# Start the first-quarter gate scatter one panel earlier, with the gate split, spread and index waits done per token tile

A Trainium2 kernel in raw Bass, reviewed for correctness before it was run.

## The reference

~~~python
import jax, jax.numpy as jnp
from jax import lax
import numpy as np
D_MODEL = 1024
BATCH = 1
SEQ = 256
DEPTH = 2
N_MIXERS = 2
CONV_WIDTH = 3
MLA_HEADS = 8
Q_LORA = 384
KV_LORA = 256
QK_NOPE = 128
QK_ROPE = 64
QK_HEAD = QK_NOPE + QK_ROPE
V_HEAD = 128
ROPE_THETA = 10000.0
ATTN_BLOCK = 128
PEER_HEADS = 8
PEER_KEYS = 128
PEER_EXPERTS = PEER_KEYS * PEER_KEYS
PEER_DKEY = 256
PEER_HALF = PEER_DKEY // 2
PEER_TOPK = 16
PEER_CHUNK = 128
NORM_EPS = 1e-6
kernel_name = "hybrid_shortconv_mla_peer_adaln"
def rms_norm(x, g):
    xf = x.astype(jnp.float32)
    y = xf * lax.rsqrt(jnp.mean(xf * xf, axis=-1, keepdims=True) + NORM_EPS)
    return (y * g.astype(jnp.float32)).astype(x.dtype)
def modulate(x, g, shift, scale):
    return rms_norm(x, g) * (1 + scale[:, None, :]) + shift[:, None, :]
def short_conv_mixer(h, w_in, w_conv, w_out):
    b_gate, c_gate, v = jnp.split(h @ w_in, 3, axis=-1)
    u = c_gate * v
    conv = lax.conv_general_dilated(
        u, w_conv[:, None, :].astype(u.dtype), window_strides=(1,),
        padding=[(CONV_WIDTH - 1, 0)], dimension_numbers=("NWC", "WIO", "NWC"),
        feature_group_count=D_MODEL)
    return (b_gate * conv) @ w_out
def apply_rope(x, cos, sin):
    half = x.shape[-1] // 2
    x1, x2 = x[..., :half], x[..., half:]
    return jnp.concatenate([x1 * cos - x2 * sin, x1 * sin + x2 * cos], axis=-1)
def mla_mixer(h, positions, w_in, q_a_g, kv_a_g, w_qb, w_kvb, q_g, k_g, w_out):
    B, S, _ = h.shape
    q_lat, kv_lat, k_rope = jnp.split(h @ w_in, [Q_LORA, Q_LORA + KV_LORA], axis=-1)
    q = (rms_norm(q_lat, q_a_g) @ w_qb).reshape(B, S, MLA_HEADS, QK_HEAD)
    kv = (rms_norm(kv_lat, kv_a_g) @ w_kvb).reshape(B, S, MLA_HEADS, QK_NOPE + V_HEAD)
    k_nope, v = kv[..., :QK_NOPE], kv[..., QK_NOPE:]
    k = jnp.concatenate(
        [k_nope, jnp.broadcast_to(k_rope[:, :, None, :], (B, S, MLA_HEADS, QK_ROPE))], axis=-1)
    q = rms_norm(q, q_g)
    k = rms_norm(k, k_g)
    inv_freq = ROPE_THETA ** (-jnp.arange(0, QK_ROPE, 2, dtype=jnp.float32) / QK_ROPE)
    ang = positions[..., None].astype(jnp.float32) * inv_freq
    cos = jnp.cos(ang)[:, :, None, :].astype(h.dtype)
    sin = jnp.sin(ang)[:, :, None, :].astype(h.dtype)
    q = jnp.concatenate([q[..., :QK_NOPE], apply_rope(q[..., QK_NOPE:], cos, sin)], axis=-1)
    k = jnp.concatenate([k[..., :QK_NOPE], apply_rope(k[..., QK_NOPE:], cos, sin)], axis=-1)
    scale = QK_HEAD ** -0.5
    outs = []
    for start in range(0, S, ATTN_BLOCK):
        end = start + ATTN_BLOCK
        s = jnp.einsum("bqhd,bkhd->bhqk", q[:, start:end], k[:, :end]).astype(jnp.float32) * scale
        mask = (start + jnp.arange(ATTN_BLOCK))[:, None] >= jnp.arange(end)[None, :]
        p = jax.nn.softmax(jnp.where(mask, s, -jnp.inf), axis=-1).astype(v.dtype)
        outs.append(jnp.einsum("bhqk,bkhd->bqhd", p, v[:, :end]))
    o = jnp.concatenate(outs, axis=1).reshape(B, S, MLA_HEADS * V_HEAD)
    return o @ w_out
def peer_mixer(h, w_q, subkeys, u_tab, v_tab):
    B, S, D = h.shape
    tokens = h.reshape(-1, PEER_CHUNK, D)
    def chunk_fn(xc):
        C = xc.shape[0]
        q = (xc @ w_q).reshape(C, PEER_HEADS, 2, PEER_HALF)
        s = jnp.einsum("chpd,hpnd->chpn", q, subkeys).astype(jnp.float32)
        top_s, top_i = lax.top_k(s, PEER_TOPK)
        cand = top_s[:, :, 0, :, None] + top_s[:, :, 1, None, :]
        best_s, best_pos = lax.top_k(cand.reshape(C, PEER_HEADS, PEER_TOPK * PEER_TOPK), PEER_TOPK)
        ia = jnp.take_along_axis(top_i[:, :, 0], best_pos // PEER_TOPK, axis=-1)
        ib = jnp.take_along_axis(top_i[:, :, 1], best_pos % PEER_TOPK, axis=-1)
        expert = ia * PEER_KEYS + ib
        g = jax.nn.softmax(best_s, axis=-1).astype(xc.dtype)
        act = jax.nn.gelu(jnp.einsum("chkd,cd->chk", u_tab[expert], xc), approximate=False) * g
        return jnp.einsum("chk,chkd->cd", act, v_tab[expert])
    return lax.map(chunk_fn, tokens).reshape(B, S, D)
def setup_inputs(seed: int = 0) -> dict:
    key = jax.random.key(seed)
    ks = jax.random.split(key, 24)
    f32 = jnp.float32
    n_conv = (DEPTH + N_MIXERS - 1) // N_MIXERS
    n_mla = DEPTH // N_MIXERS
    D = D_MODEL
    def nrm(k, shape, std):
        return jax.random.normal(k, shape, f32) * std
    def gain(k, shape):
        return 1.0 + 0.02 * jax.random.normal(k, shape, f32)
    x = jax.random.normal(ks[0], (BATCH, SEQ, D), f32)
    c = jax.random.normal(ks[1], (BATCH, D), f32)
    positions = jnp.broadcast_to(jnp.arange(SEQ, dtype=jnp.int32)[None, :], (BATCH, SEQ))
    return {
        "x": x,
        "c": c,
        "positions": positions,
        "tok_norm": gain(ks[2], (DEPTH, D)),
        "ch_norm": gain(ks[3], (DEPTH, D)),
        "ada_w": nrm(ks[4], (DEPTH, D, 6 * D), 0.5 * D ** -0.5),
        "ada_b": nrm(ks[5], (DEPTH, 6 * D), 0.02),
        "conv_in_w": nrm(ks[6], (n_conv, D, 3 * D), D ** -0.5),
        "conv_w": nrm(ks[7], (n_conv, CONV_WIDTH, D), CONV_WIDTH ** -0.5),
        "conv_out_w": nrm(ks[8], (n_conv, D, D), D ** -0.5),
        "mla_in_w": nrm(ks[9], (n_mla, D, Q_LORA + KV_LORA + QK_ROPE), D ** -0.5),
        "q_a_norm": gain(ks[10], (n_mla, Q_LORA)),
        "kv_a_norm": gain(ks[11], (n_mla, KV_LORA)),
        "q_b_w": nrm(ks[12], (n_mla, Q_LORA, MLA_HEADS * QK_HEAD), Q_LORA ** -0.5),
        "kv_b_w": nrm(ks[13], (n_mla, KV_LORA, MLA_HEADS * (QK_NOPE + V_HEAD)), KV_LORA ** -0.5),
        "q_norm": gain(ks[14], (n_mla, QK_HEAD)),
        "k_norm": gain(ks[15], (n_mla, QK_HEAD)),
        "mla_out_w": nrm(ks[16], (n_mla, MLA_HEADS * V_HEAD, D), (MLA_HEADS * V_HEAD) ** -0.5),
        "peer_q_w": nrm(ks[17], (DEPTH, D, PEER_HEADS * PEER_DKEY), D ** -0.5),
        "peer_subkeys": nrm(ks[18], (DEPTH, PEER_HEADS, 2, PEER_KEYS, PEER_HALF), PEER_HALF ** -0.5),
        "peer_u": nrm(ks[19], (DEPTH, PEER_EXPERTS, D), D ** -0.5),
        "peer_v": nrm(ks[20], (DEPTH, PEER_EXPERTS, D), 0.5),
    }
def reference(x, c, positions, tok_norm, ch_norm, ada_w, ada_b, conv_in_w, conv_w, conv_out_w,
              mla_in_w, q_a_norm, kv_a_norm, q_b_w, kv_b_w, q_norm, k_norm, mla_out_w,
              peer_q_w, peer_subkeys, peer_u, peer_v):
    c_act = jax.nn.silu(c)
    for i in range(DEPTH):
        mod = c_act @ ada_w[i] + ada_b[i]
        sh1, sc1, g1, sh2, sc2, g2 = jnp.split(mod, 6, axis=-1)
        h = modulate(x, tok_norm[i], sh1, sc1)
        j = i // N_MIXERS
        if i % N_MIXERS == 0:
            y = short_conv_mixer(h, conv_in_w[j], conv_w[j], conv_out_w[j])
        else:
            y = mla_mixer(h, positions, mla_in_w[j], q_a_norm[j], kv_a_norm[j], q_b_w[j],
                          kv_b_w[j], q_norm[j], k_norm[j], mla_out_w[j])
        x = x + g1[:, None, :] * y
        h = modulate(x, ch_norm[i], sh2, sc2)
        x = x + g2[:, None, :] * peer_mixer(h, peer_q_w[i], peer_subkeys[i], peer_u[i], peer_v[i])
    return x
_drawn_inputs = setup_inputs
def setup_inputs(seed=0):
    import zlib
    import numpy as np
    out = dict(_drawn_inputs(seed))
    spreads = {}
    factors = {'tok_norm': 3.017,
     'ch_norm': 19.67,
     'q_a_norm': 8.0,
     'kv_a_norm': 8.0,
     'q_norm': 8.0,
     'k_norm': 8.0}
    for name, (base, spread) in spreads.items():
        noise = np.random.default_rng([zlib.crc32(name.encode()), seed]).standard_normal(out[name].shape)
        drawn = base * np.exp(spread * noise) if base else spread * noise
        out[name] = __import__('jax').numpy.asarray(drawn.astype(out[name].dtype))
    for name, factor in factors.items():
        out[name] = (out[name] * factor).astype(out[name].dtype)
    return out
~~~

## The kernel before

This version passed the check below.

Parts that the change does not touch are left out, as marked.

~~~python
from contextlib import ExitStack
import numpy as np
import concourse.bass as bass
from concourse import mybir
F32 = mybir.dt.float32
F32R = mybir.dt.float32r
BF16 = mybir.dt.bfloat16
F16 = mybir.dt.float16
U32 = mybir.dt.uint32
I32 = mybir.dt.int32
ALU = mybir.AluOpType
ACT = mybir.ActivationFunctionType
AX = mybir.AxisListType
P = 128
D = 1024
KB = D // P
T = 256
TT = T // P
HEADS = 8
Q_LORA, KV_LORA, ROPE, NOPE, VH = 384, 256, 64, 128, 128
HALF_ROPE = ROPE // 2
QB, KVB = Q_LORA // P, KV_LORA // P
KEYS, TOPK = 128, 16
PAIRS = 2 * HEADS
SEL = HEADS * TOPK
EPS = 1e-6
QK_HEAD = NOPE + ROPE
RAW = 4
HI, LO = 4, 2
HI_LEAD = HI - 1
ADA = 6
ADA_FIRST = 40
QUART = KEYS // 4
AHEAD = QUART
GT = 16
DUP = 4
AFTER = (1, 2, 3, 5, 6, 7)
SEARCH = [p for h in range(HEADS) for p in [("q", 2 * h), ("q", 2 * h + 1)] + ([("u", AFTER.index(h))] if h in AFTER else [])]
EARLY = len(AFTER)
POOL_AHEAD = 6
EXP_AFTER = 5
TURN = (11, 13)
SCATTER = 14
FIRST = KEYS // 8
def groups_after(j):
    n = AHEAD - EARLY - SCATTER
    return range((j - SCATTER) * FIRST // n, (j - SCATTER + 1) * FIRST // n)
QUAD = 4
CANDS = 64
CAND_ROWS = ((0, 0, 1, 16), (16, 1, 3, 8), (40, 4, 4, 4), (56, 8, 8, 1))
G_SCALE = 2.0 ** 14
NEG = -3.0e38
C_ID, C_ONE, C_MASK = 0, 128, 256
C_HEAD = 640
C_GROUP = C_HEAD + 15
C_FIRST = C_GROUP + 12
C_SPREAD = C_FIRST + 8
C_FREQ = C_SPREAD + 2 * P
C_N = C_FREQ + 1
V_TOK, V_CH, V_ADAB, V_CONV, V_QA, V_KVA, V_QN, V_KN = 0, 16, 32, 128, 152, 155, 157, 160
V_N = 164
STAGES = [("conv_in", 24), ("conv_out", 8), ("sel0", 22), ("ahead0", 26), ("mix0", 192), ("last0", 32),
          ("mla_in", 7), ("v_b", 2), ("k_b", 4), ("q_b", 6), ("mla_out", 8),
          ("sel1", 22), ("ahead1", 26), ("mix1", 192), ("last1", 32)]
# ... lines 65 to 73 left out
WIDTHS = {BASE["q_b"] + _j: 2 * Q_LORA for _j in range(6)} | {BASE["k_b"] + _j: 2 * KV_LORA for _j in range(4)}
MLA_ORDER = (3, 4, 5, 6, 0, 1, 2)
PAIRS_IN_ORDER = ("conv_in", "conv_out", "sel0", "mla_in", "mla_out", "sel1")
QB_ORDER = (4, 5, 0, 1, 2, 3)
TWO_PI = 2.0 * np.pi
# ... lines 79 to 82 left out
ROUND = 12582912.0
def program(nc, xT_in, c_in, pos_in, vec_in, con_in, ada_in, pan_in, key_in, iota_in, u_in, v_in, out):
    ctx = ExitStack()
    with ctx:
        def sb(name, shape, dt=F32):
            return ctx.enter_context(nc.sbuf_tensor(name, shape, dt))
        def sem(name):
            return ctx.enter_context(nc.semaphore(name))
# ... lines 91 to 182 left out
        banks = lambda b, n: ctx.enter_context(nc.psum_tensor(f"bank{b}", [P, n * 512], F32))
# ... lines 184 to 186 left out
        PAN = ps[0:2]
        STAT = ps[2]
        SC = ps[3:5]
        TR = ps[5:7]
        OV = ps[7]
        YB = ps[2:6]
        GB = ps[6:8]
        BC = (SC[0], SC[1], STAT, SC[0], SC[1])
        angle_a, angle_b = OV[:, 0:T], OV[:, T:2 * T]
        q_lat = [ps[5][:, 0:T], ps[6][:, 0:T], ps[5][:, T:2 * T]]
        VB = [ps[b] for b in (3, 4, 7, 1)]
        QN = [ps[b] for b in (0, 1, 5, 0)]
# ... lines 199 to 311 left out
        def _(sp):
# ... lines 313 to 384 left out
            for t in range(TT):
                for g in range(2):
                    sp.wait_ge(yt_added, 4 + 2 * t + g + 1)
                    part = lambda a: a.rearrange("p (k t) -> p k t", t=T)[:, 4 * g:4 * g + 4, t * P:(t + 1) * P]
                    sp.dma_start(part(out), part(xT[:])).then_inc(s_out, 16)
            sp.wait_ge(s_out, 64)
        @block.tensor
        def _(pe):
# ... lines 393 to 424 left out
            def first_pair(hi, lo, count, wait, acts=norm_act, fill=0):
                slots = []
                for half in range(2):
                    if half:
                        busy(STAT, fill)
                    pair_hi(hi, count, slots, acts, half * KB // 2, (half + 1) * KB // 2, wait if half == 0 else None)
                pair_lo(lo, count, slots, acts)
            def conv_pair():
# ... lines 433 to 537 left out
            def scatter(l, par, count):
                pe.wait_ge(hot_ready, count)
                pe.wait_ge(g_read, count)
                hb = hot_b[:, par, :].rearrange("p (t b) -> p t b", t=GT)
                hg = hot_g[:, par, :].rearrange("p (t x a) -> p t x a", x=2, t=GT)
                for t in range(GT):
                    for x in range(2):
                        mm = pe.matmul(GB[par][:, t * QUART:(t + 1) * QUART], hb[:, t, :], hg[:, t, x, :],
                                       start=(x == 0), stop=(x == 1))
                mm.then_inc(g_done, 1)
            def peer(l):
# ... lines 549 to 561 left out
                for i, (kind, n) in enumerate(SEARCH):
                    if i == 0:
                        first_pair(norm_hi, norm_ready, KB * (2 * l + 1), lambda p: wait_u(l, f"sel{l}", p, 0, 0, p + 1))
                    if i > 1:
                        u_panel(l, f"sel{l}", i, 0, 0, i + 1, PAN[i % 2])
                    if i and SEARCH[i - 1][0] == "q":
                        scores(i - 1, *divmod(SEARCH[i - 1][1], 2))
                def turn(t):
                    pe.wait_ge(dec_done, TT * l + t + 1)
                    for x in range(2):
                        chosen = eq[t].rearrange("p (n j) -> p n j", j=TOPK)[:, x * SEL:(x + 1) * SEL]
                        for j in range(TOPK):
                            pe.matmul(GB[t][:, x * P:(x + 1) * P], chosen[:, :, j], ident_b[:],
                                      start=(j == 0), stop=(j == TOPK - 1))
                    mm = pe.transpose(GB[t][:, 2 * P:3 * P], gate[:, t, :], ident)
                    mm.then_inc(idx_done, 1)
                for j in range(AHEAD - EARLY):
                    if j in TURN:
                        turn(TURN.index(j))
                    u_panel(l, f"ahead{l}", j, 0, 0, len(SEARCH) + 1 + j, PAN[j % 2])
                    for g in groups_after(j) if j >= SCATTER else ():
                        scatter(l, g % 2, 64 * l + g + 1)
                for n in range(4):
                    pe.matmul(YB[n][:], zero[:], act_hi[:, 0:512], start=True, stop=False, skip_group_check=True)
                for q in range(3):
                    with pe.Fori(0, 8) as it:
                        for s in range(2):
                            j = 64 * q + 4 * s
                            wide_u_panel(l, f"mix{l}", j, 8, it, it * 4 + (96 * l + 32 * q + 2 * s + 1), PAN[0])
                            pe.wait_ge(wt_ready, it * 2 + (64 * l + 16 * q + s + 1))
                            v_panel(f"mix{l}", j + 1, 8, it, s, 0)
                            wide_u_panel(l, f"mix{l}", j + 2, 8, it, it * 4 + (96 * l + 32 * q + 2 * s + 2), PAN[1])
                            scatter_side(l, s, it * 2 + (64 * l + 16 * (q + 1) + s + 1))
                            v_panel(f"mix{l}", j + 3, 8, it, s, 1)
                with pe.Fori(0, 7) as it:
                    for s in range(2):
                        pe.wait_ge(wt_ready, it * 2 + (64 * l + 48 + s + 1))
                        v_panel(f"last{l}", 2 * s, 4, it, s, 0)
                        v_panel(f"last{l}", 2 * s + 1, 4, it, s, 1)
                pe.wait_ge(wt_ready, 64 * l + 48 + 14 + 1)
                for e in range(2):
                    v_panel(f"last{l}", e, 4, 7, 0, e)
                def turn_y(t):
# ... lines 605 to 799 left out
        def _(act):
            def split_hi(stage, j, unroll=0, it=0):
# ... lines 802 to 804 left out
                act.wait_ge(pan_done, n)
                nc.scalar.copy(w_hi[:, slot, 0:width], raw[:, slot, 0:width]).then_inc(hi_done, 1)
            def split_act(n, c0, width):
                act.wait_ge(f32_ready, n)
                nc.scalar.copy(act_hi[:, c0:c0 + width], lat[:, c0:c0 + width]).then_inc(act_hi_ready, 1)
            def warm(func):
                nc.scalar.activation(warm_to[:], eps[:], func)
# ... lines 812 to 826 left out
            def conv_high(k):
                act.wait_ge(conv_gated, k + 1 if k < KB // 2 else KB)
                if k >= KB // 2 + 2:
                    act.wait_ge(conv_split, k - 1)
                nc.scalar.copy(conv_act[0][k], conv_ps[k]).then_inc(conv_hi, 1)
            def residual_panels(stage, after):
                warm(ACT.Sqrt)
# ... lines 834 to 841 left out
            def copy_low(l, stage, j, unroll, it, bank, slot):
                act.wait_ge(pan_done, ring(stage, j, unroll, it)[3] + HI)
                nc.scalar.copy(ring_g[:, bass.ds(slot * T, T)], bank[:, T:2 * T]).then_inc(lo_copied, 1)
            def gelu_sum(slot):
                g = ring_g[:, bass.ds(slot * T, T)]
                nc.scalar.activation(g, g, ACT.Gelu).then_inc(u_gelu, 1)
            def copy_gates(quarter, par, count, token0):
                act.wait_ge(g_done, count + 2)
                g = arena[:, quarter % 2 * QUART * T:(quarter % 2 + 1) * QUART * T].rearrange("p (a t) -> p a t", t=T)
                nc.scalar.copy(g[:, :, bass.ds(token0, GT)], GB[par][:].rearrange("p (t a) -> p a t", a=QUART)
                               ).then_inc(g_read, 1)
            def copy_first(quarter, count, token0):
                act.wait_ge(g_done, count + 2)
                g = arena[:, quarter % 2 * QUART * T:(quarter % 2 + 1) * QUART * T].rearrange("p (a t) -> p a t", t=T)
                for n in range(2):
                    i = nc.scalar.copy(g[:, :, bass.ds(token0 + n * (GT // 2), GT // 2)],
                                       GB[n][:].rearrange("p (t x a) -> p x a t", x=2, a=QUART)[:, 0])
                i.then_inc(g_first, 1)
            def split_weighted(par, count):
                act.wait_ge(w_mul, count)
                nc.scalar.copy(wt_hi[:, par, :], w32[:]).then_inc(wt_hi_ready, 1)
            def peer(l):
                rms_of(2 * l + 2)
                act.sem_inc(pan_read[l], 2)
                normalise(2 * l + 2, l, 3)
                warm(ACT.Gelu)
                for i, (kind, n) in enumerate(SEARCH):
                    split_hi(f"sel{l}", i + HI_LEAD)
                    if kind == "q":
                        act.wait_ge(pan_done, ring(f"sel{l}", i)[3] + HI)
                        nc.scalar.copy(q_sb[:, n % 2, :], PAN[i % 2][:, 0:T]).then_inc(pan_read[l], 1)
                    else:
                        gelu(l, f"sel{l}", i, 0, 0, PAN[i % 2], n)
                def turned(t):
                    act.wait_ge(idx_done, TT * l + t + 1)
                    nc.scalar.mul(g32_t[:, t * P:(t + 1) * P], GB[t][:, 2 * P:3 * P], G_SCALE
                                  ).then_inc(gate_copied, 1)
                    for n, to in enumerate((ia_t, ib_t)):
                        i = nc.scalar.copy(to[:, t * P * DUP:(t + 1) * P * DUP].rearrange("p (t r) -> p t r", r=DUP),
                                           GB[t][:, n * P:(n + 1) * P].unsqueeze(2).broadcast_to([P, P, DUP]))
                    i.then_inc(idx_copied, 1)
                    if t == TT - 1:
                        act.wait_ge(gate_parts, l + 1)
                        for part, to in ((g_high, gh_t), (g_low, gl_t)):
                            i = nc.scalar.copy(to[:].rearrange("p (t r) -> p t r", r=DUP),
                                               part.unsqueeze(2).broadcast_to([P, T, DUP]))
                        i.then_inc(gates_spread, 1)
                for j in range(AHEAD - EARLY):
                    if j in TURN:
                        turned(TURN.index(j))
                    split_hi(f"ahead{l}", j + HI_LEAD)
                    gelu(l, f"ahead{l}", j, 0, 0, PAN[j % 2], EARLY + j)
                    if j == EXP_AFTER:
                        act.wait_ge(gate_in, l + 1)
                        nc.scalar.copy(keyx, top_i.rearrange("p t n -> p (t n)")).then_inc(keys_cast, 1)
                        nc.scalar.activation(gate, gate, ACT.Exp).then_inc(gate_exp, 1)
                        warm(ACT.Gelu)
                    if j == EXP_AFTER + 3:
                        act.wait_ge(ranks_ready, l + 1)
                        for x, f in enumerate((row_f, col_f)):
                            i = nc.scalar.copy(rank_places(1, x), f[:, SEL:2 * SEL].unsqueeze(2).broadcast_to([P, SEL, QUAD]))
                        i.then_inc(ranks_cast, 1)
                    for g in groups_after(j) if j >= SCATTER else ():
                        copy_gates(0, g % 2, 64 * l + g + 1, g * GT)
                split_weighted(0, 64 * l + 1)
                def split_part(part, ready, count, done):
                    act.wait_ge(ready, count)
                    nc.scalar.copy(part(wt_hi[:, 0, :]), part(w32[:])).then_inc(done, 1)
                def mix_body(q, it, end):
                        for s in range(2):
# ... lines 912 to 920 left out
                            copy_low(l, f"mix{l}", j + 2, 8, it, PAN[1], it * 4 + (2 * s + 1))
                            copy_first(q + 1, it * 2 + (64 * l + 16 * (q + 1) + s + 1), (it * 2 + s) * GT)
                            if end and s:
                                split_part(rest, w_mul, it * 2 + (64 * l + 16 * q + s + 2), wt_hi_ready)
                            else:
                                split_weighted(1 - s, it * 2 + (64 * l + 16 * q + s + 2))
                            act.wait_ge(u_summed, it * 4 + (96 * l + 32 * q + 2 * s + 4))
# ... lines 928 to 965 left out
            act.wait_ge(rstd_spread, 1)
            nc.scalar.copy(rstd[:, T:2 * T], STAT[:, T:2 * T]).then_inc(rstd0_copied, 1)
            for j in range(2):
                split_hi("conv_in", j)
# ... lines 970 to 996 left out
            def copy_keys(j):
                act.wait_ge(pan_done, ring("k_b", j)[3] + HI)
                c = slice(j * 2 * T, (j + 1) * 2 * T)
                nc.scalar.copy(kn[:, c], PAN[j % 2][:]).then_inc(evac["k_b"], 1)
                act.wait_ge(evac["k_b"], j + 1)
                nc.scalar.activation(sqk[:, c], kn[:, c], ACT.Square).then_inc(head_sq, 1)
# ... lines 1003 to 1014 left out
            for k in range(KVB):
                act.wait_ge(f32_ready, k + 1)
                nc.scalar.copy(kv_act[0][k], SC[k][:, 0:T]).then_inc(act_hi_ready, 1)
            act.wait_ge(trig_in, 1)
            nc.scalar.activation(sinb, sinb, ACT.Sin)
# ... lines 1020 to 1030 left out
            for k, count in ((0, 2), (2, 2), (1, 3)):
                act.wait_ge(f32_ready, KVB + count)
                nc.scalar.copy(norm_act[0][k], q_lat[k]).then_inc(act_hi_ready, 1)
            copy_keys(1)
            split_hi("q_b", 1)
# ... lines 1036 to 1070 left out
            for i in range(HEADS + 3):
                if 2 <= i <= HEADS + 1:
                    act.wait_ge(p_tr, i - 1)
                    nc.scalar.copy(pT[:, i % 2, :], TR[i % 2][:, 0:384]).then_inc(p_copied, 1)
                if i < HEADS:
                    act.wait_ge(s_masked, i + 1)
# ... lines 1077 to 1081 left out
                if i >= 3:
                    h = i - 3
                    act.wait_ge(o_done, h + 1)
                    nc.scalar.copy(act_hi[:, h * T:(h + 1) * T], (OV, STAT)[h % 2][:, 0:T]).then_inc(o_hi, 1)
            residual_panels("mla_out", "sel1")
            peer(1)
        @block.gpsimd
        def _(pool):
            def split_lo(stage, j, unroll=0, it=0):
# ... lines 1091 to 1097 left out
                pool.tensor_tensor(w_lo[:, lo_slot, 0:width], raw[:, slot, 0:width],
                                   w_hi[:, slot, 0:width].bitcast(F32), ALU.subtract).then_inc(lo_done, 1)
            def select_panels(l):
                for j in range(len(SEARCH)):
# ... lines 1102 to 1106 left out
            for half in range(2):
                c = slice(half * KB * T // 2, (half + 1) * KB * T // 2)
                by_block = lambda a: a.rearrange("p (k t) -> p k t", t=T)
                pool.tensor_tensor(by_block(act32[:, c]), by_block(xT[:, c]),
                                   rstd[:, T:2 * T].unsqueeze(1).broadcast_to([P, KB // 2, T]), ALU.mult).then_inc(by_rstd, 1)
            for j in range(24):
                split_lo("conv_in", j)
# ... lines 1114 to 1131 left out
        def _(dve):
            def split_lo(stage, j, unroll=0, it=0):
# ... lines 1134 to 1137 left out
                dve.tensor_tensor(w_lo[:, lo_slot, 0:width], raw[:, slot, 0:width], w_hi[:, slot, 0:width].bitcast(F32),
                                  ALU.subtract).then_inc(lo_done, 1)
            def wait_product(stage, j, unroll=0, it=0):
                dve.wait_ge(pan_done, ring(stage, j, unroll, it)[3] + HI)
# ... lines 1142 to 1171 left out
            def normalised_lo(n, l, s0):
                sh = mod_col(l, s0)
                for k in range(KB):
                    dve.wait_ge(norm_hi, KB * (n - 1) + k + 1)
                    c = slice(k * T, (k + 1) * T)
                    dve.scalar_tensor_tensor(out=act_lo[:, c], in0=act32[:, c], scalar=mod[:, sh + k:sh + k + 1],
                                             in1=act_hi[:, c].bitcast(F32), op0=ALU.add, op1=ALU.subtract
                                             ).then_inc(norm_ready, 1)
            def add_to_x(stage, l, last_count, between=None):
                for j in range(KB):
# ... lines 1182 to 1187 left out
                    if j < KB - 1:
# ... lines 1189 to 1191 left out
                        if j == 0:
                            dve.tensor_copy(sq_part, sqk)
                        else:
                            i = dve.tensor_tensor(sq_part if j < KB - 2 else sq_sum, sq_part, sqk, ALU.add)
                i.then_inc(sq_summed, 1)
                dve.drain()
                dve.sem_inc(x_ready, 1)
            def best_first(sets, release=0):
                for src, vals, _, _ in sets:
                    dve.max(vals[:, 0:8], src)
                dve.drain()
                for src, vals, idx, _ in sets:
                    dve.max_index(idx[:, 0:8], vals[:, 0:8], src)
                for i, (src, vals, _, spare) in enumerate(sets):
                    r = dve.match_replace(spare, vals[:, 0:8], src, NEG)
                    if i % TT == TT - 1 and i < release * TT:
                        r.then_inc(sc_used, 1)
                dve.drain()
            def best_second(sets):
                for _, vals, _, spare in sets:
                    dve.max(vals[:, 8:16], spare)
                dve.drain()
                for _, vals, idx, spare in sets:
                    dve.max_index(idx[:, 8:16], vals[:, 8:16], spare)
                dve.drain()
            def select(l):
                tiles = range(TT)
                tops = topv.rearrange("p (t x n) -> p t x n", t=TT, x=2)
                cands = cand.rearrange("p (t n) -> p t n", t=TT)
                def halves(h):
                    return [(SC[p][:, t * P:(t + 1) * P], tops[:, t, p, :],
                             top_i[:, t, (p * HEADS + h) * TOPK:(p * HEADS + h + 1) * TOPK],
                             work[:, (2 * p + t) * P:(2 * p + t + 1) * P]) for p in range(2) for t in tiles]
                def pairs(h):
                    return [(cands[:, t, :], best_v[:, t, h * TOPK:(h + 1) * TOPK],
                             best_p[:, t, h * TOPK:(h + 1) * TOPK], cwork[:, t * CANDS:(t + 1) * CANDS]) for t in tiles]
                def add_halves():
                    for c0, i0, rows, width in CAND_ROWS:
                        dve.tensor_tensor(cands[:, :, c0:c0 + rows * width].rearrange("p t (i j) -> p t i j", j=width),
                                          tops[:, :, 0, i0:i0 + rows].unsqueeze(3).broadcast_to([P, TT, rows, width]),
                                          tops[:, :, 1, 0:width].unsqueeze(2).broadcast_to([P, TT, rows, width]), ALU.add)
                    dve.drain()
                for h in range(HEADS):
                    dve.wait_ge(sc_done, 16 * l + 2 * h + 2)
                    sets = halves(h) + (pairs(h - 1) if h else [])
                    best_first(sets, 2)
                    best_second(sets)
# ... lines 1239 to 1242 left out
                bv = hk(best_v)
                lows = iter(range(POOL_AHEAD, SCATTER + 1))
                def next_lo():
                    split_lo(f"ahead{l}", next(lows))
                dve.tensor_tensor(hk(gate), bv, bv[:, :, 0:1].broadcast_to([P, TT * HEADS, TOPK]), ALU.subtract
                                  ).then_inc(gate_in, 1)
                if l == 0:
                    dve.wait_ge(s_iota, 32)
                    dve.tensor_copy(ident_b[:], ident)
                    dve.tensor_copy(iota[:], iota_w.rearrange("p (b r) -> p b r", r=GT)[:, :, 0])
                    dve.drain()
                rank = best_p.rearrange("p t n -> p (t n)")
# ... lines 1255 to 1259 left out
                dve.wait_ge(lo_done, ring(f"ahead{l}", POOL_AHEAD - 1)[3] + RAW)
                next_lo()
                dve.scalar_tensor_tensor(out=row_f, in0=dec_u[:, 1, :], scalar=-6.0, in1=row_f, op0=ALU.add, op1=ALU.max)
                dve.drain()
# ... lines 1264 to 1267 left out
                dve.drain()
                next_lo()
                dve.scalar_tensor_tensor(out=col_f, in0=row_f, scalar=16.0, in1=col_f, op0=ALU.mult, op1=ALU.min)
                dve.scalar_tensor_tensor(out=from_f, in0=row_f, scalar=48.0, in1=from_f, op0=ALU.add, op1=ALU.min)
                dve.drain()
                dve.tensor_tensor(col_f, col_f, from_f, ALU.min)
                dve.drain()
                dve.tensor_tensor(col_f, rank, col_f, ALU.subtract).then_inc(ranks_ready, 1)
                dve.drain()
                next_lo()
                for x, f in enumerate((row_f, col_f)):
                    dve.tensor_copy(rank_places(0, x), f[:, 0:SEL].unsqueeze(2).broadcast_to([P, SEL, QUAD]))
                dve.wait_ge(gate_exp, l + 1)
                dve.tensor_reduce(esum, hk(gate), AX.X, ALU.add)
                dve.drain()
                dve.reciprocal(esum, esum)
                next_lo()
                dve.drain()
                dve.tensor_tensor(hk(gate), hk(gate), esum.unsqueeze(2).broadcast_to([P, TT * HEADS, TOPK]), ALU.mult)
                for t in tiles:
                    if t == 1:
                        dve.wait_ge(ranks_cast, l + 1)
                    place = dec_f[t].rearrange("p (n r) -> p n r", r=QUAD).unsqueeze(2).broadcast_to(
                        [P, 2 * SEL, TOPK // QUAD, QUAD])
                    ranks = iota[:, 0:TOPK].rearrange("p (j r) -> p j r", r=QUAD).unsqueeze(1).broadcast_to([P, 2 * SEL, TOPK // QUAD, QUAD])
                    dve.tensor_tensor(eq[t].rearrange("p (n j r) -> p n j r", n=2 * SEL, r=QUAD), place, ranks, ALU.is_equal)
                    dve.drain()
                    next_lo()
                    if t == 0:
                        dve.wait_ge(keys_cast, l + 1)
                    grid = eq[t].rearrange("p (g k j) -> p g k j", g=2 * HEADS, k=TOPK)
                    dve.tensor_tensor(grid, grid, keyx[:, t * 2 * SEL:(t + 1) * 2 * SEL].rearrange("p (g j) -> p g j", j=TOPK)
                                      .unsqueeze(2).broadcast_to([P, 2 * HEADS, TOPK, TOPK]), ALU.mult)
                    dve.drain()
                    dve.sem_inc(dec_done, 1)
                    next_lo()
                next_lo()
                dve.wait_ge(gate_copied, TT * (l + 1))
                dve.tensor_copy(g_high, g32_t[:])
                dve.drain()
                dve.tensor_tensor(g_low, g32_t[:], g_high, ALU.subtract).then_inc(gate_parts, 1)
                dve.wait_ge(idx_copied, TT * (l + 1))
            each = lambda a, n, token0: (a[:, bass.ds(token0 * DUP, GT * DUP)].rearrange("p (t r) -> p t r", r=DUP)
                                         .unsqueeze(2).broadcast_to([P, GT, n // DUP, DUP]))
            wide = lambda a: a.rearrange("p (t b r) -> p t b r", t=GT, r=DUP)
            numbers = lambda a0, n: (iota[:, a0:a0 + n].rearrange("p (b r) -> p b r", r=DUP)
                                     .unsqueeze(1).broadcast_to([P, GT, n // DUP, DUP]))
            def second_key_hots(par, count, token0):
                dve.wait_ge(g_done, count)
                dve.tensor_tensor(wide(hot_b[:, par, :]), each(ib_t, KEYS, token0), numbers(0, KEYS), ALU.is_equal)
            def first_key_hots(quarter, par, token0):
                dve.tensor_tensor(wide(hot_a[:, par, :]), each(ia_t, QUART, token0),
                                  numbers(quarter * QUART, QUART), ALU.is_equal)
                dve.drain()
                for x, g in enumerate((gh_t, gl_t)):
                    part = hot_g[:, par, :].rearrange("p (t x a r) -> p t x a r", t=GT, x=2, r=DUP)[:, :, x]
                    i = dve.tensor_tensor(part, wide(hot_a[:, par, :]), each(g, QUART, token0), ALU.mult)
                i.then_inc(hot_ready, 1)
            def add_gates(quarter, nth, token0):
                dve.wait_ge(g_first, nth)
                g = arena[:, quarter % 2 * QUART * T:(quarter % 2 + 1) * QUART * T].rearrange("p (a t) -> p a t", t=T)
                for n in range(2):
                    two = GB[n][:].rearrange("p (t x a) -> p x a t", x=2, a=QUART)
                    to = g[:, :, bass.ds(token0 + n * (GT // 2), GT // 2)]
                    i = dve.tensor_tensor(to, two[:, 1], to, ALU.add)
                i.then_inc(g_read, 1)
            def sum_products(nth, bank, slot):
# ... lines 1335 to 1337 left out
            def weigh(slot, key, count, gelus=0):
# ... lines 1339 to 1342 left out
                dve.tensor_tensor(w32[:], ring_g[:, bass.ds(slot * T, 2 * T)], arena[:, bass.ds(key * T, 2 * T)],
                                  ALU.mult).then_inc(w_mul, 1)
            def weigh_part(part, key, done):
                dve.drain()
                dve.tensor_tensor(part(w32[:]), part(ring_g[:, 0:2 * T]), part(arena[:, key * T:(key + 2) * T]), ALU.mult
                                  ).then_inc(done, 1)
            def split_part(part, hi_done_of_part, count):
                dve.wait_ge(hi_done_of_part, count)
                return dve.tensor_tensor(part(wt_lo[:, 0, :]), part(w32[:]), part(wt_hi[:, 0, :]).bitcast(F32), ALU.subtract)
            def split_weighted(par, count):
                dve.wait_ge(wt_hi_ready, count)
                dve.tensor_tensor(wt_lo[:, par, :], w32[:], wt_hi[:, par, :].bitcast(F32), ALU.subtract
                                  ).then_inc(wt_ready, 1)
            def reduced(out_ap, shift):
                dve.tensor_scalar(angle_b, ang, 1.0 / TWO_PI, shift / TWO_PI, ALU.mult, ALU.add)
                dve.drain()
                dve.tensor_scalar(angle_b, angle_b, ROUND, None, ALU.add)
                dve.drain()
                dve.tensor_scalar(angle_b, angle_b, -ROUND, None, ALU.add)
                dve.drain()
                for part, src, to in ((PI_1, ang, out_ap), (PI_2, out_ap, out_ap), (PI_3, out_ap, angle_a)):
                    dve.scalar_tensor_tensor(out=to, in0=angle_b, scalar=-part, in1=src, op0=ALU.mult, op1=ALU.add)
                    dve.drain()
                if shift:
                    dve.tensor_scalar(angle_a, angle_a, shift, None, ALU.add)
                    dve.drain()
                return dve.tensor_scalar(out_ap, angle_a, 3.1415925, -3.1415925, ALU.min, ALU.max)
            def experts(l):
                for j in range(SCATTER, AHEAD - EARLY):
                    for g in groups_after(j):
                        second_key_hots(g % 2, 64 * l + g + 1, g * GT)
                        if g == 0:
                            dve.wait_ge(gates_spread, l + 1)
                        first_key_hots(0, g % 2, g * GT)
                    split_lo(*((f"ahead{l}", j + 1) if j + 1 < AHEAD - EARLY else (f"mix{l}", 0)))
                weigh(0, 0, 64 * l + 16 + 2)
                split_weighted(0, 64 * l + 1)
                def mix_body(q, it, end):
                    for s in range(2):
                        j = 64 * q + 4 * s
                        token0 = (it * 2 + s) * GT
                        split_lo(f"mix{l}", j + 1, 8, it)
                        second_key_hots(s, it * 2 + (64 * l + 16 * (q + 1) + s + 1), token0)
                        split_lo(f"mix{l}", j + 2, 8, it)
                        sum_products(it * 4 + (96 * l + 32 * q + 2 * s + 1), PAN[0], it * 4 + 2 * s)
                        if end and s:
                            weigh_part(most, (q + 1) % 2 * QUART, w_most)
                        first_key_hots(q + 1, s, token0)
                        split_lo(f"mix{l}", j + 3, 8, it)
                        if end and s:
                            split_part(most, wt_hi_most, 3 * l + q + 1)
                        if l == 0:
                            ada1_row(it * 2 + (16 * q + s), s)
                        if not (end and s):
                            weigh(it * 4 + (2 * s + 2), it * 4 + (q % 2 * QUART + 2 * s + 2), 64 * l + 16 * (q + 1) + 2)
                        split_lo(f"mix{l}", j + 4, 8, it)
                        sum_products(it * 4 + (96 * l + 32 * q + 2 * s + 2), PAN[1], it * 4 + (2 * s + 1))
                        add_gates(q + 1, it * 2 + (48 * l + 16 * q + s + 1), token0)
                        if end and s:
                            weigh_part(rest, (q + 1) % 2 * QUART, w_mul)
                            split_part(rest, wt_hi_ready, it * 2 + (64 * l + 16 * q + s + 2)).then_inc(wt_ready, 1)
                        else:
                            split_weighted(1 - s, it * 2 + (64 * l + 16 * q + s + 2))
                    if l == 0:
# ... lines 1407 to 1446 left out
            def peer(l):
# ... lines 1448 to 1451 left out
                experts(l)
            def rotate(a, b, gains_at, by_cos, to, blocks):
                wide = lambda ap: ap.rearrange("p (i t) -> p i t", t=T)
                cs = cosb.unsqueeze(1).broadcast_to([P, blocks, T])
# ... lines 1456 to 1465 left out
            def attention():
# ... lines 1467 to 1473 left out
                def latent_rstd(n):
                    dve.wait_ge(lat_rms, n)
                    dve.reciprocal(rstd[:, 2 * n:2 * n + TT], rms[:, 2 * n:2 * n + TT]).then_inc(lat_rstd, 1)
                def scale_latent(k, to):
                    dve.scalar_tensor_tensor(out=to, in0=lat[:, k * T:(k + 1) * T], scalar=vec[:, V_QA + k:V_QA + k + 1],
                                             in1=STAT[:, T:2 * T], op0=ALU.mult, op1=ALU.mult).then_inc(f32_ready, 1)
                def latent_lo(n, to, x, hi):
                    dve.wait_ge(act_hi_ready, n)
                    dve.tensor_tensor(to, x, hi.bitcast(F32), ALU.subtract).then_inc(act_ready, 1)
                for k in range(KVB):
                    copy_latent(k, QB + k)
# ... lines 1485 to 1524 left out
                def invert_key_rms():
# ... lines 1526 to 1528 left out
                    dve.tensor_copy(rk_rope.rearrange("p (h r) -> p h r", r=HALF_ROPE),
                                    rstd[:, 8:24].unsqueeze(2).broadcast_to([P, TT * HEADS, HALF_ROPE])).then_inc(key_rstd, 1)
                dve.wait_ge(rope_sq, 2)
                rotate(TR[0][:], TR[1][:], V_QN + 1, qr_cos, rotq, 2).then_inc(rope_done, 1)
# ... lines 1533 to 1562 left out
                def output_lo(h):
                    dve.wait_ge(o_hi, h + 1)
                    c = slice(h * T, (h + 1) * T)
                    dve.tensor_tensor(act_lo[:, c], (OV, STAT)[h % 2][:, 0:T], act_hi[:, c].bitcast(F32),
                                      ALU.subtract).then_inc(o_copied, 1)
                for i in range(HEADS + 4):
                    if i < HEADS:
# ... lines 1570 to 1674 left out
def shape_constants():
# ... lines 1676 to 1688 left out
    con[:, C_FREQ] = np.tile(freq.astype(np.float32), 4)
    return con
def kernel(x, c, positions, tok_norm, ch_norm, ada_w, ada_b, conv_in_w, conv_w, conv_out_w,
# ... lines 1692 to 1713 left out
    rope_in = [np.tile(mla_in_w[0][:, lora + h * HALF_ROPE:lora + (h + 1) * HALF_ROPE], (1, 4)) for h in range(2)]
# ... lines 1715 to 1723 left out
    ropes = lambda v: [np.tile(v[NOPE + h * HALF_ROPE:NOPE + (h + 1) * HALF_ROPE], 4)[:, None] for h in range(2)]
# ... lines 1725 to 1743 left out
    ins = [nc.dram_tensor("in_" + n, a.shape, mybir.dt.from_np(a.dtype), kind="ExternalInput").ap() for n, a in arrays.items()]
    out = nc.dram_tensor("out", (P, KB * T), F32, kind="ExternalOutput").ap()
# ... lines 1746 to 1749 left out
~~~

## The change

The first-quarter gate scatter is moved from look-ahead panel 14 to 13, so its 16 token groups spread over 13 panels instead of 12. To allow that, the high/low split of the transposed gates and their DUP-wide spread are done per tile of 128 tokens. Groups 0 to 7 then need only tile 0, and groups 8 to 15 need tile 1. The index and gate waits of the vector engine become per tile, and the tensor engine gets its own wait before it overwrites the second gate bank.

~~~diff
--- before.py
+++ after.py
@@ -39,9 +39,9 @@
 EARLY = len(AFTER)
 POOL_AHEAD = 6
 EXP_AFTER = 5
 TURN = (11, 13)
-SCATTER = 14
+SCATTER = 13
 FIRST = KEYS // 8
 def groups_after(j):
     n = AHEAD - EARLY - SCATTER
     return range((j - SCATTER) * FIRST // n, (j - SCATTER + 1) * FIRST // n)
@@ -579,8 +579,10 @@
                     if j in TURN:
                         turn(TURN.index(j))
                     u_panel(l, f"ahead{l}", j, 0, 0, len(SEARCH) + 1 + j, PAN[j % 2])
                     for g in groups_after(j) if j >= SCATTER else ():
+                        if g == 1:
+                            pe.wait_ge(idx_copied, TT * (l + 1))
                         scatter(l, g % 2, 64 * l + g + 1)
                 for n in range(4):
                     pe.matmul(YB[n][:], zero[:], act_hi[:, 0:512], start=True, stop=False, skip_group_check=True)
                 for q in range(3):
@@ -879,14 +881,13 @@
                     for n, to in enumerate((ia_t, ib_t)):
                         i = nc.scalar.copy(to[:, t * P * DUP:(t + 1) * P * DUP].rearrange("p (t r) -> p t r", r=DUP),
                                            GB[t][:, n * P:(n + 1) * P].unsqueeze(2).broadcast_to([P, P, DUP]))
                     i.then_inc(idx_copied, 1)
-                    if t == TT - 1:
-                        act.wait_ge(gate_parts, l + 1)
-                        for part, to in ((g_high, gh_t), (g_low, gl_t)):
-                            i = nc.scalar.copy(to[:].rearrange("p (t r) -> p t r", r=DUP),
-                                               part.unsqueeze(2).broadcast_to([P, T, DUP]))
-                        i.then_inc(gates_spread, 1)
+                    act.wait_ge(gate_parts, TT * l + t + 1)
+                    for part, to in ((g_high, gh_t), (g_low, gl_t)):
+                        i = nc.scalar.copy(to[:, t * P * DUP:(t + 1) * P * DUP].rearrange("p (t r) -> p t r", r=DUP),
+                                           part[:, t * P:(t + 1) * P].unsqueeze(2).broadcast_to([P, P, DUP]))
+                    i.then_inc(gates_spread, 1)
                 for j in range(AHEAD - EARLY):
                     if j in TURN:
                         turned(TURN.index(j))
                     split_hi(f"ahead{l}", j + HI_LEAD)
@@ -1213,8 +1214,14 @@
                 dve.drain()
                 for _, vals, idx, spare in sets:
                     dve.max_index(idx[:, 8:16], vals[:, 8:16], spare)
                 dve.drain()
+            def gate_part(l, t):
+                c = slice(t * P, (t + 1) * P)
+                dve.wait_ge(gate_copied, TT * l + t + 1)
+                dve.tensor_copy(g_high[:, c], g32_t[:, c])
+                dve.drain()
+                dve.tensor_tensor(g_low[:, c], g32_t[:, c], g_high[:, c], ALU.subtract).then_inc(gate_parts, 1)
             def select(l):
                 tiles = range(TT)
                 tops = topv.rearrange("p (t x n) -> p t x n", t=TT, x=2)
                 cands = cand.rearrange("p (t n) -> p t n", t=TT)
@@ -1294,20 +1301,16 @@
                     dve.drain()
                     next_lo()
                     if t == 0:
                         dve.wait_ge(keys_cast, l + 1)
+                    else:
+                        gate_part(l, 0)
                     grid = eq[t].rearrange("p (g k j) -> p g k j", g=2 * HEADS, k=TOPK)
                     dve.tensor_tensor(grid, grid, keyx[:, t * 2 * SEL:(t + 1) * 2 * SEL].rearrange("p (g j) -> p g j", j=TOPK)
                                       .unsqueeze(2).broadcast_to([P, 2 * HEADS, TOPK, TOPK]), ALU.mult)
                     dve.drain()
                     dve.sem_inc(dec_done, 1)
                     next_lo()
-                next_lo()
-                dve.wait_ge(gate_copied, TT * (l + 1))
-                dve.tensor_copy(g_high, g32_t[:])
-                dve.drain()
-                dve.tensor_tensor(g_low, g32_t[:], g_high, ALU.subtract).then_inc(gate_parts, 1)
-                dve.wait_ge(idx_copied, TT * (l + 1))
             each = lambda a, n, token0: (a[:, bass.ds(token0 * DUP, GT * DUP)].rearrange("p (t r) -> p t r", r=DUP)
                                          .unsqueeze(2).broadcast_to([P, GT, n // DUP, DUP]))
             wide = lambda a: a.rearrange("p (t b r) -> p t b r", t=GT, r=DUP)
             numbers = lambda a0, n: (iota[:, a0:a0 + n].rearrange("p (b r) -> p b r", r=DUP)
@@ -1369,13 +1372,17 @@
                 return dve.tensor_scalar(out_ap, angle_a, 3.1415925, -3.1415925, ALU.min, ALU.max)
             def experts(l):
                 for j in range(SCATTER, AHEAD - EARLY):
                     for g in groups_after(j):
+                        if g % (P // GT) == 0:
+                            dve.wait_ge(idx_copied, TT * l + g // (P // GT) + 1)
                         second_key_hots(g % 2, 64 * l + g + 1, g * GT)
-                        if g == 0:
-                            dve.wait_ge(gates_spread, l + 1)
+                        if g % (P // GT) == 0:
+                            dve.wait_ge(gates_spread, TT * l + g // (P // GT) + 1)
                         first_key_hots(0, g % 2, g * GT)
                     split_lo(*((f"ahead{l}", j + 1) if j + 1 < AHEAD - EARLY else (f"mix{l}", 0)))
+                    if j == SCATTER:
+                        gate_part(l, 1)
                 weigh(0, 0, 64 * l + 16 + 2)
                 split_weighted(0, 64 * l + 1)
                 def mix_body(q, it, end):
                     for s in range(2):
~~~

## The check

The check is the build for the chip, then a run in the instruction-level simulator with its race detector on. The run must end, and the outputs must be finite and agree with the reference within bounds. The ways it can end:

A. it passes
B. a data race: two accesses to the same memory (SBUF, PSUM or DRAM) that nothing orders, a PSUM bank conflict among them
C. a semaphore race: a wait that different increments can meet, or an increment or clear that is not ordered with a wait and can change what the wait sees
D. deadlock or hang: instructions wait on each other for ever, whether the build finds the cycle, the simulator stops, or the run times out
E. NaN or inf turns up in an output or on the way
F. wrong values: finite, but they differ from the reference by more than the check allows
G. a read of memory that was never written or still holds another tile's data, or an access out of bounds
H. the build refuses the kernel: no space, an operand or instruction that the hardware rules do not allow, or a check of the builder such as low-precision accumulation
I. the chip stops the program with an error

## The review, before the run

**Group schedule.** `AHEAD - EARLY` is 26, so n = 13. `groups_after` gives g=0 at j=13, 1 at 14, 2 at 15, 3 at 16, 4–5 at 17, 6, 7, 8 at 18–20, 9–10 at 21, 11, 12, 13 at 22–24, and 14–15 at 25. That is 16 groups, and PE, ACT and DVE use the same function.

**Low-part panels.** `range(POOL_AHEAD, SCATTER + 1)` is now 6..13, eight items. `next_lo()` is called four times before the tile loop and twice per tile, which makes eight; the ninth call was removed. `experts` continues with `j + 1` = 14..25 and then mix 0. No panel is skipped or repeated.

**Semaphore counts.** `gate_parts` rises once per `gate_part`, twice per layer, and ACT waits `TT * l + t + 1`. `gates_spread` rises once per `turned`, and DVE waits `TT * l + g // 8 + 1` at g=0 and g=8. `gate_copied` and `idx_copied` already rose per tile. Each of these has one incrementing engine.

**Bank GB[0].** `turned(0)` reads it and scatter 0 overwrites it. DVE waits `idx_copied` at `TT*l+1` before the group 0 hots, and PE waits `hot_ready`, so the order is transitive. The increment sits on ACT's last copy, after the gate `mul`. The Trainium skill's PSUM page describes the ScalarE queue as strict FIFO.

**Bank GB[1].** The old end-of-select wait for both tiles is gone, so group 1 hots no longer carry that full wait explicitly. `if g == 1: pe.wait_ge(idx_copied, TT * (l + 1))` restores it directly. Scatter 0 shares no bank with turn 1. Later reuse is still held by `g_read`.

**Deadlock, tile 0.** ACT in `turned(0)` (j=11) waits for `gate_part(l, 0)`. DVE reaches that after low panel 12, which needs panel 10 done and high panel 12 (ACT j=9). `gate_part` needs `gate_copied`, issued earlier inside the same `turned(0)`. That needs turn 0, which needs `dec_done` 1, raised before DVE enters t=1. No cycle.

**Deadlock, tile 1.** ACT in `turned(1)` (j=13) waits for `gate_part(l, 1)`, which follows group 0 hots and `split_lo` 14. The hots need `gates_spread` 1 from `turned(0)`. Panel 14 low needs panel 12 done and high 14 (ACT j=11). Turn 1 needs `dec_done` 2, raised before low panel 13. PE's g=1 wait needs only the copies of `turned(1)`. No cycle.

**Double-group panels.** At j=17, hots 5 need scatter 3 (PE j=16), and panel 16's low part was issued at DVE j=15. The panels at j=21 and j=25 work the same way.

**Partial tiles in flight.** ACT writes columns 512–1023 of `ia_t`, `ib_t`, `gh_t` and `gl_t` while DVE reads columns below 512 for groups 0–7. These are disjoint. `gate_part(l, 1)` writes columns 128–255 of `g_high` and `g_low` after ACT's tile 0 read of columns 0–127.

**Arena.** `copy_gates` for g=0 now runs at ACT j=13, but after `turned(1)`. That call has waited for `idx_done` 2 and `gate_parts` 2, so turn 1's reads and both DVE gate splits are finished.

**DVE hazards.** The drain stands between writing `g_high` and subtracting it. `eq[1]` is drained before `gate_part(l, 0)` and is multiplied only afterwards.

**Shapes and numerics.** The `[P, P, DUP]` broadcast matches the 512-column destination slice. The arithmetic per element is unchanged.

**Least trusted place.** `g_high` and `g_low` are used as views, and their allocation is not shown. `gate_part(l, 0)` now writes them while `eq[1]`, the tile 1 part of `keyx` and `gate[:, 1, :]` are live. Formerly all three were dead. A layout sharing those bytes would break it. Likewise, group 0 hots now precede the guaranteed end of turn 1, which matters only if `hot_b`, `hot_a` or `hot_g` shares bytes with `eq[1]` or `gate`. The hots are indexed as three-dimensional buffers used throughout the mix. The visible selection scratch totals roughly 35 KiB against about 64 KiB of arena, so overlap seems unnecessary.

Chances: A 86%, B 5%, C 1%, D 3%, E 0.5%, F 3%, G 0.5%, H 0.5%, I 0.5%.

Forecast: A

## The result

The version passed the check. It also gave the right result on a Trainium2 chip.

## An earlier try

An earlier version of this change failed with a data race:

~~~text
PsumBankConflict: PSUM bank conflict (core 0): PE WRITE(bank7) and the earlier Activation READ(bank7) both use PSUM bank 7, partitions 0-31, and nothing orders them: the earlier instruction is Activation instruction #168 and engine PE is only synchronized with Activation instructions through #166. Two engines may not access one 2048-byte PSUM bank within the same 32-partition quadrant at the same time, reads included and whether or not their bytes overlap (here partitions 0-127 on Activation and 0-127 on PE): the bank is one single-ported RAM per partition and the hardware does not arbitrate. On trn2 the NEFF runs to completion and NRT reports TRAINIUM_NC_ERROR_TYPE_PSUM_COLLISION (NRT_EXEC_COMPLETED_WITH_ERR, code 1004), a colliding read can return corrupted data and a colliding Activation or DVE write is mostly dropped; measured for every pairing of a PE write, an Activation read or write and a DVE read or write in one block, clean across quadrants and across banks. Order the two with a semaphore wait, or put them on different banks. (neuron-cc's scheduler fences such pairs, in a pass concourse does not run; Tile serializes the accesses to each PSUM bank.)
[cut]
~~~

From that version to this one:

~~~diff
--- before.py
+++ after.py
@@ -574,18 +574,20 @@
                             pe.matmul(GB[t][:, x * P:(x + 1) * P], chosen[:, :, j], ident_b[:],
                                       start=(j == 0), stop=(j == TOPK - 1))
                     mm = pe.transpose(GB[t][:, 2 * P:3 * P], gate[:, t, :], ident)
                     mm.then_inc(idx_done, 1)
                 for j in range(AHEAD - EARLY):
                     if j in TURN:
                         turn(TURN.index(j))
                     u_panel(l, f"ahead{l}", j, 0, 0, len(SEARCH) + 1 + j, PAN[j % 2])
                     for g in groups_after(j) if j >= SCATTER else ():
+                        if g == 1:
+                            pe.wait_ge(idx_copied, TT * (l + 1))
                         scatter(l, g % 2, 64 * l + g + 1)
                 for n in range(4):
                     pe.matmul(YB[n][:], zero[:], act_hi[:, 0:512], start=True, stop=False, skip_group_check=True)
                 for q in range(3):
                     with pe.Fori(0, 8) as it:
                         for s in range(2):
                             j = 64 * q + 4 * s
                             wide_u_panel(l, f"mix{l}", j, 8, it, it * 4 + (96 * l + 32 * q + 2 * s + 1), PAN[0])
                             pe.wait_ge(wt_ready, it * 2 + (64 * l + 16 * q + s + 1))
~~~

## Which parts matter

Each of these was run through the same check:

- the change without its part at lines 883 to 888 (from `if t == TT - 1:`) of the kernel before: read memory that it had not written, or went out of bounds ("RuntimeError: Attempt to read data for sbuf tensor arena (id: 19) accessed memory that's partially uninitialized")
- the change without its part at lines 1304 to 1378 (from `next_lo()`) of the kernel before: was refused by the build ("StopIteration:  /   line 1681, in _: peer(0) /   line 1460, in peer: select(l)")

## Why

**Bank 7 before the second scatter.** `GB = ps[6:8]`, so `GB[1]` is bank 7. `turned(1)` on ACT reads it three times: the `nc.scalar.mul` into `g32_t`, then the two index copies. Scatter 1 on PE overwrites it.

In this version `if g == 1: pe.wait_ge(idx_copied, TT * (l + 1))` orders the two. `idx_copied` is raised by the last index copy of `turned(1)`.

The earlier try lacked only this wait and failed with a PE WRITE to bank 7 that nothing ordered after an Activation READ of bank 7. PE's other waits there do not reach far enough:
- `hot_ready` for group 1 follows `gate_part(l, 1)` on DVE. That waits for `gate_copied`, which covers the `mul` but not the two copies after it. The message's gap, read #168 against synchronised through #166, fits those two copies, though the instructions were not counted out.
- `g_read` counts earlier scatter evacuations, not turns.

The old code had `dve.wait_ge(idx_copied, TT * (l + 1))` before any group's hots, so `hot_ready` carried the order for both banks. Making that wait per tile removed the cover for bank 7.

**Bank 6.** Scatter 0 needs no such line. At g = 0 DVE waits for `idx_copied` at `TT * l + 1`, after all three reads of `GB[0]` in `turned(0)`, and then raises `hot_ready`. The race detector accepts this.

**Gate halves.** ACT now waits `gate_parts` at `TT * l + t + 1` and spreads only `part[:, t * P:(t + 1) * P]`. With the old ACT block left in place, `gate_parts` at l + 1 is met in layer 0 by tile 0's split alone, while ACT reads all 256 columns.

That run stopped on a partially uninitialised read of `arena`. This fits `g_high` or `g_low` being a view into `arena` whose tile 1 half is unwritten, but the message names neither. By count, the old block would also raise `gates_spread` once per layer against a wait for 2 at g = 8; that run stopped before showing it.

**Low-part iterator.** `range(POOL_AHEAD, SCATTER + 1)` now yields 6 to 13, eight items. Four calls to `next_lo()` stand before the tile loop and four inside it, so the ninth had to go. With the DVE part left out the build raised StopIteration in `select(l)`, as this count gives. `experts` continues at `j + 1` = 14.

**No cycle.** In DVE order, tile 0's `dec_done` precedes `gate_part(l, 0)`, and tile 1's precedes `gate_part(l, 1)`. PE's `turn(t)` waits for that `dec_done`. ACT's `mul` waits for `idx_done` and raises `gate_copied` before ACT waits for `gate_parts`. DVE waits for `gate_copied` only after it has released the turn.

Putting `gate_part(l, t)` before its own tile's `dec_done` release would close a ring: DVE waits for ACT, ACT for PE, PE for DVE (not run).

**Arena reuse.** `copy_gates` for g = 0 writes into `arena[:, 0:QUART * T]` at ACT j = 13, after `turned(1)` has waited for `gate_parts` and issued its spreads. So both DVE splits are over.

**Not settled.** The layout of the scratch views lies in lines left out. No run removes the DVE waits on `idx_copied` or `gates_spread` singly, or moves `gate_part(l, 1)`. Whether the earlier start saves time is not shown.

## On a chip

This version also gave the right result on a Trainium2 chip. A single run on a chip shows one timing: the Trainium skill's PSUM page states that hardware does not arbitrate two engines on one bank and quadrant, and that near the edge of the overlap a read can be wrong without the error being raised. One right run on a chip is therefore weaker evidence about bank 7 than the race detector's pass.

## The review in hindsight

The forecast was right. The deciding step was the paragraph on `GB[1]`. It saw that "The old end-of-select wait for both tiles is gone", and that `if g == 1: pe.wait_ge(idx_copied, TT * (l + 1))` "restores it directly". The earlier try shows that this line separates a pass from a bank conflict. The count of eight `next_lo()` calls was also borne out, since the run without the DVE part ended in StopIteration.

One suspicion was weighed without a line of code. The review wrote that scratch of "roughly 35 KiB against about 64 KiB of arena" meant that "overlap seems unnecessary". The 35 KiB is not worked out, and room to avoid an overlap is no proof that none exists. The run with the old ACT block stopped on a read of `arena`, which fits the gate halves lying there, so sharing was a real question. Its arena paragraph covers a different hazard, `copy_gates` writing over the gate halves; for this one the evidence is the pass itself.

For `GB[1]` it could also have said why `hot_ready` was not enough: it carries `gate_copied`, hence the `mul`, but not the two index copies that follow.

## What to carry to other kernels

When one wait for a whole buffer is split into waits per part, list every access the old wait ordered through other engines, PSUM banks included. Here a DVE wait had also kept PE off a bank that ACT was still reading. A semaphore raised by the first of several reads does not cover the later ones, so find which instruction carries the increment. When a semaphore comes to count parts instead of wholes, change the producer, the wait values and the slice read together, and recount any iterator whose length follows the same constant.
